# A change to a kernel

A Trainium2 kernel in raw Bass. Each change is traced through the code before it is run; then its result is given, and at the end why.

## The inputs

From the reference program:

~~~python
D_MODEL = 1024
BATCH = 1
SEQ = 256
DEPTH = 1
MIX_WIDTH = D_MODEL
FNET_WIDTH = MIX_WIDTH // 2
FNET_GROUPS = 4
FNET_GROUP_DIM = FNET_WIDTH // FNET_GROUPS
HEAD_DIM = 64
N_Q_HEADS = (MIX_WIDTH - FNET_WIDTH) // HEAD_DIM
N_KV_HEADS = 2
GQA_GROUP = N_Q_HEADS // N_KV_HEADS
ATTN_WIDTH = N_Q_HEADS * HEAD_DIM
KV_WIDTH = N_KV_HEADS * HEAD_DIM
IN_WIDTH = FNET_WIDTH + ATTN_WIDTH + 2 * KV_WIDTH
D_FF = 2752
GRID_W = 64
AXIS_DIM = HEAD_DIM // 2
ROPE_THETA = 10000.0
Q_BLOCK = 128
EPS = 1e-6
DEPTH_2 = 2
N_A = DEPTH_2 // 2
N_B = DEPTH_2 - N_A
CONV_W = 3
N_HEADS = 8
HEAD_DIM_2 = D_MODEL // N_HEADS
BLOCK = 256
TOPK = 3
Q_CHUNK = 32
ROT_DIM = HEAD_DIM_2 // 4
ROPE_THETA_2 = 500000.0
MEM_LEN = 256
MEM_HEADS = 4
MEM_HEAD_DIM = D_MODEL // MEM_HEADS
D_FF_2 = ((8 * D_MODEL + 3 * 256 - 1) // (3 * 256)) * 256
_drawn_inputs = setup_inputs
def setup_inputs(seed=0):
    out = dict(first_inputs(seed))
    for name, value in second_inputs(seed + 1).items():
        if name != "x":
            out[name + "_2"] = value
    return out
def setup_inputs(seed=0):
    import zlib
    import numpy as np
    out = dict(_drawn_inputs(seed))
    spreads = {}
    factors = {'fnet_b': 2.73,
     'q_norm': 8.0,
     'k_norm': 8.0,
     'norm_mem_2': 8.0,
     'norm_memkv_2': 8.0,
     'norm_ffn_2': 3.566,
     'norm_final_2': 2.799,
     'kv_norm_2': 8.0}
    for name, (base, spread) in spreads.items():
        noise = np.random.default_rng([zlib.crc32(name.encode()), seed]).standard_normal(out[name].shape)
        drawn = base * np.exp(spread * noise) if base else spread * noise
        out[name] = __import__('jax').numpy.asarray(drawn.astype(out[name].dtype))
    for name, factor in factors.items():
        out[name] = (out[name] * factor).astype(out[name].dtype)
    return out
~~~

## The kernel

This version passes the check below. Parts that the changes do not touch are left out, as marked.

~~~python
from contextlib import ExitStack
import numpy as np
import concourse.bass as bass
from concourse import mybir
F32 = mybir.dt.float32
F32R = mybir.dt.float32r
I32 = mybir.dt.int32
ALU = mybir.AluOpType
ACT = mybir.ActivationFunctionType
AX = mybir.AxisListType
P = 128
S = 256
# ... lines 13 to 24 left out
GQ_DIM, MEM_DIM, MOBA_DIM = 64, 256, 128
GQ_HEADS = 10
# ... lines 27 to 39 left out
ADD = {n: i for i, n in enumerate(ADDS)}
DOWNS = {n: i for i, n in enumerate(a for a in ADDS if a.startswith("down"))}
# ... lines 42 to 63 left out
PAIR, OUT, EMPTIED, REST, RESTS, TAKEN = {}, {}, {}, {}, [], {}
_taken = 0
_count, _emptied = {"drained": 0, "copied_out": 0}, {}
for _name, _pairs in PAIRS:
    for _j, _p in enumerate(_pairs):
# ... lines 69 to 79 left out
            _emptied[_p] = ("taken", _taken)
        if _name not in NARROW:
            REST[_name, _j] = len(RESTS)
            RESTS.append((_name, _j))
AHEAD = {"gqa": 1, "mem0": 5, "moba": 5, "mem1": 5}
O0, O1 = ("o", 0), ("o", 1)
PIECES = {
    "gqa": {0: ([(1, 0, 4)], [(1, 4, 7)], [(1, 7, 8), (2, 0, 2)]), 1: ([], [(2, 2, 6)], [(2, 6, 8), (3, 0, 1)]),
            2: ([], [(3, 1, 5)], [(3, 5, 8)]), 3: ([], [(O0, 0, 4)], [(O0, 4, 6), (O1, 0, 2)], [(O0, 6, 7), (O1, 2, 7)])},
    "mem0": {0: ([(5, 0, 4)], [(5, 4, 8), (6, 0, 3)]), 1: ([], [(6, 3, 8), (7, 0, 1)]), 2: ([], [(7, 1, 8)]),
             3: ([], [(O0, 0, 4), (O1, 0, 2)], [(O1, 2, 4), (O0, 4, 6)])},
    "moba": {0: ([(5, 0, 8), (6, 0, 8)], [(7, 0, 8)]), 1: ([], [(8, 0, 8)]), 2: ([], [(9, 0, 8)]), 3: ([], [(10, 0, 7)]),
             4: ([], [(10, 7, 8), (11, 0, 6)]), 5: ([], [(11, 6, 8), (12, 0, 5)]), 6: ([], [(12, 5, 8), (13, 0, 4)]),
             7: ([], [(13, 4, 8), (O0, 0, 3)], [(O0, 3, 7)])},
# ... lines 94 to 100 stand in the diff
ROPES = [p for p in MOBA if p[0] in "qk"]
VECTORS = [("ffn1_norm", KB), ("mix_norm", KB), ("ffn2_norm", KB), ("final_norm", KB), ("norm_mix0", KB),
           ("norm_mix1", KB), ("norm_mem0", KB), ("norm_mem1", KB), ("norm_memkv0", KB), ("norm_memkv1", KB),
           ("norm_ffn0", KB), ("norm_ffn1", KB), ("norm_final", KB), ("kv_norm", KB), ("conv_w", 3 * KB),
           ("fnet_b", 4), ("q_norm", 1), ("k_norm", 1)]
CONSTS = [("head_ones", 2), ("ident", P), ("axial_cos", S), ("axial_sin", S), ("causal", P), ("inv_freq", 1)]
FOURIER = [("dft_feature", 2 * P), ("dft_cos", NT * S), ("dft_sin", NT * S)]
def columns(table):
    at, out = 0, {}
    for name, n in table:
        out[name] = (at, at + n)
        at += n
    return out, at
VCOL, NV = columns(VECTORS)
CCOL, NC = columns(CONSTS)
FCOL, NF = columns(FOURIER)
SUMS = ["x0", "mem", "mix", "ffn2", "mix0", "mem0", "ffn0", "mix1", "mem1", "ffn1", "final"]
SUM = {n: i for i, n in enumerate(SUMS)}
FOLDED = [n for n in SUMS if n != "final"]
FOLD = {n: i for i, n in enumerate(FOLDED)}
SPREADS = ["x0", "mem", "mix", "ffn2", "mix0", "mix0 first", "ffn0", "mix1", "ffn1", "final"]
SPREAD_AT = {n: i + 1 for i, n in enumerate(SPREADS)}
OPERANDS = ["x0", "memkv0", "mix", "ffn2", "mix0", "mem0", "ffn0", "memkv1", "kv", "mix1", "mem1", "ffn1"]
OPERAND = {n: i for i, n in enumerate(OPERANDS)}
# ... lines 125 to 139 left out
def program(nc, weights, x_t, mem_t, vectors, consts, fourier, fnet_w, positions, out_t):
    ctx = ExitStack()
    with ctx:
        def sb(name, shape, dt=F32):
            return ctx.enter_context(nc.sbuf_tensor(name, shape, dt))
        def sem(name):
            return ctx.enter_context(nc.semaphore(name))
# ... lines 147 to 151 left out
        mn = sb("mn", [P, KB, 2, S], F32R)
# ... lines 153 to 157 left out
        con = sb("con", [P, NC])
# ... lines 159 to 163 left out
        pos = m_cos[:].bitcast(I32)
# ... lines 165 to 173 left out
        col_x = sb("col_x", [P, NT])
        col_m = sb("col_m", [P, NT])
        col_1 = sb("col_1", [P, NT])
        q_scale = sb("q_scale", [P, 2, NT])
        z_s = sb("z_s", [P, 2, S + 2])
        gu_s = [scratch[:, 2 * i:2 * i + 2, :] for i in range(3)]
        probs = [scratch[:, 2 * i:2 * i + 2, :] for i in range(2)]
        probs_t = [scratch[:, 4 + 2 * i:6 + 2 * i, :] for i in range(2)]
        conv_s = [scratch[:, 0:2, :], scratch[:, 2:4, :]]
        value_parts = h[:, KB:2 * KB].rearrange("p a b s -> p (a b s)").rearrange("p (l t d) -> p l t d", l=2, t=NT)
        turned_parts = [h[:, 2 * KB + 2 * i:2 * KB + 2 * i + 2] for i in range(2)]
        weighted = scratch[:, 0, :]
        wide = scratch[:, 0:5, :].rearrange("p a (b r) -> p (a b) r", r=P)
        tap_s = scratch[:, 4:6, :]
# ... lines 188 to 193 stand in the diff
        acc = [bank[:, 4 + i, :].rearrange("p (a s) -> p a s", a=2) for i in range(4)]
        stat = acc[3]
        feat = bank[:, 2 * B, :].rearrange("p (a s) -> p a s", a=2)
        seq = [bank[:, 2 * B + 1, :].rearrange("p (a s) -> p a s", a=2), acc[3]]
        mixed_s = [scratch[:, 4 + g, :] for g in range(4)]
        cos_table = [v_s[:, 0, P:2 * P]] + [v_s[:, 1, g * P:(g + 1) * P] for g in range(1, 4)]
        sin_table = [f_w[:, g, :] for g in range(4)]
        def pair_banks(name, j):
            return bank[:, 2 * PAIR[name, j]:2 * PAIR[name, j] + 2, :]
        def v(name, i=0):
            if name == "gain2":
                return gain2[:, i:i + 1]
            a = VCOL[name][0] + i
            return vec[:, a:a + 1]
        def c(name):
            a, b = CCOL[name]
            return con[:, a:b]
        def both(t, n=2, rows=P):
            return t.rearrange("p (o s) -> p o s", o=1).to_broadcast([rows, n, S])
        def rows_of(tile, k0, k1):
            return tile.rearrange("p (m k) c -> p m k c", m=2)[:, :, k0:k1, :]
        def pair(b):
            return slice(2 * b, 2 * b + 2)
        landed = [sem(f"weights_landed{i}") for i in range(RING)]
        start_landed = [sem(f"start_landed{i}") for i in range(2 * KP + 2)]
        gain_landed = sem("gain_landed")
        start_hi, start_lo = sem("start_hi"), sem("start_lo")
# ... lines 221 to 226 stand in the diff
        tile_done = sem("tile_done")
        taken, rest_copied, drained, copied_out = sem("taken"), sem("rest_copied"), sem("drained"), sem("copied_out")
        acc_done = sem("acc_done")
        gated, whole, h_rounded, h_split = sem("gated"), sem("whole"), sem("h_rounded"), sem("h_split")
        added, six_added = sem("added"), sem("six_added")
        halved, lows_taken, mean_whole, root_taken = (sem(n) for n in ("halved", "lows_taken", "mean_whole", "root_taken"))
        rounded, split_done = sem("rounded"), sem("split_done")
        squared, folded, summed = sem("squared"), sem("folded"), sem("summed")
        factor, spread, spread_taken = sem("factor"), sem("spread"), sem("spread_taken")
        linked = sem("linked")
        trig_ready, trig_done = sem("trig_ready"), sem("trig_done")
        qk_widened = sem("qk_widened")
        qk_squared, qk_sum, qk_root, qk_spread, qk_normed, qk_done = (
            sem(n) for n in ("qk_squared", "qk_sum", "qk_root", "qk_spread", "qk_normed", "qk_done"))
        v_turned, v_copied = sem("v_turned"), sem("v_copied")
# ... lines 242 to 247 stand in the diff
                             "a_rounded", "a_split"))
        z_whole, tap_begun, tap_whole, tap_scaled = (sem(n) for n in ("z_whole", "tap_begun", "tap_whole", "tap_scaled"))
        y_whole, y_rounded, y_split = sem("y_whole"), sem("y_rounded"), sem("y_split")
        x_scaled = sem("x_scaled")
        head_turned = sem("head_turned")
        out_gained, out_ready, stored = sem("out_gained"), sem("out_ready"), sem("stored")
        EMPTIES = {"added": added, "drained": drained, "copied_out": copied_out, "taken": taken}
# ... lines 255 to 261 stand in the diff
            for u in range(t % RING, t + 1, RING):
                down = next((d for d in DOWNS if FIRST[d] <= u < FIRST[d] + COUNT[d]), None)
                n += 0 if u < RING else 4 if down in SHORT and u - FIRST[down] in HALVED else 2 if down else 1
            return 16 * n
        def plan(kind):
            units = []
            for n in range(UNITS[kind]):
                if kind == "moba":
                    units.append(dict(q=[q_t[:, n, :]], k=[k_t[:, n, :]], v=[v_s[:, :, n * P:(n + 1) * P]],
                                      rows=slice(0, P), blocks=(n, n + 1), causal=True, v_tile=MOBA.index(("v", n // 2))))
                else:
                    parts = PARTS[kind]
                    units.append(dict(q=[q_t[:, 2 * n + i, :] for i in range(2)],
                                      k=[k_t[:, 2 * n + i, :] for i in range(2)],
                                      v=[v_s[:, :, (2 * n + i) * P:(2 * n + i + 1) * P] for i in range(2)],
                                      rows=slice(0, P), blocks=(2 * n, 2 * n + 2), causal=False,
                                      qk_tile=max(parts.index(p) for p in (("q", n), ("k", n)) if p in parts),
                                      v_tile=parts.index(("v", n))))
            return units
        def ended(kind, n, i):
            return [piece[0] for piece in PIECES[kind][n][i] if piece[-1] == KB]
        block = ctx.enter_context(nc.Block())
        @block.sync
        def _(sp):
            for b in range(KP):
                if b:
                    sp.dma_start(x[:, pair(b), :], x_t[:, pair(b), :]).then_inc(x_landed[b], 16)
                for t in range(2):
                    sp.dma_start(rows_of(raw[t][:], 2 * b, 2 * b + 2),
                                 rows_of(weights[t], 2 * b, 2 * b + 2)).then_inc(start_landed[2 * b + t], 16)
            for i in range(2):
# ... lines 293 to 300 stand in the diff
                    sp.dma_start(raw[t % RING][:], weights[t]).then_inc(landed[t % RING], 16)
            def down_tiles(n):
                t0 = FIRST[f"down{n}"]
                for i in range(FF // 2):
                    slot = (t0 + i) % RING
                    sp.wait_ge(weight_lo, t0 + i - RING + 1)
                    for half, (d, u) in enumerate(DOWN_HALVES[2 * i:2 * i + 2]):
                        dst = raw[slot][:, 8 * half:8 * half + 8, :].rearrange("p (k m) c -> p k m c", k=2)
                        src = weights[t0 + u].rearrange("p (k m) c -> p k m c", k=2)[:, :, 4 * d:4 * d + 4, :]
                        if f"down{n}" in SHORT and u == FF // 2 - 1:
                            sp.dma_start(dst[:, 0], src[:, 0]).then_inc(landed[slot], 16)
                            for r in UPPER, LOWER:
                                sp.dma_start(dst[r, 1], src[UPPER, 1]).then_inc(landed[slot], 16)
# ... lines 314 to 319 stand in the diff
                              ("dft_sin", v_s[:, 1, 512:1024])):
                a, b = FCOL[name]
                sp.dma_start(dst, fourier[:, a:b]).then_inc(fourier_landed, 16)
            sp.dma_start(f_w, fnet_w).then_inc(fourier_landed, 16)
            tiles(4 * RING, FIRST["down0"])
            down_tiles(0)
            tiles(FIRST["w_in"], FIRST["down1"])
            down_tiles(1)
            tiles(FIRST["conv_in"], FIRST["gu2"] + 4)
            sp.wait_ge(a_scores, UNIT0["mem0"] + UNITS["mem0"])
            sp.dma_start(mem, mem_t).then_inc(mem_landed, 16)
            tiles(FIRST["gu2"] + 4, FIRST["down2"])
            down_tiles(2)
            tiles(FIRST["moba"], FIRST["down3"])
            down_tiles(3)
            for b in range(KP):
                sp.wait_ge(out_ready, b + 1)
                sp.dma_start(out_t[:, pair(b), :], work[:, pair(b), :]).then_inc(stored, 16)
            sp.wait_ge(stored, 16 * KP)
# ... lines 339 to 354 left out
        def _(pe):
# ... lines 356 to 467 left out
            def sums(name, ks=None):
                pe.wait_ge(ones_set, 2)
                if SUM[name]:
                    pe.wait_ge(spread_taken, SUM[name])
                at = acc[0] if name == "final" else stat
                blocks = [0] if name in FOLD else [0, 4, 5, 6, 7] if name == "final" else list(range(KB))
                if name in FOLD:
                    pe.wait_ge(folded, FOLD[name] + 1)
                if name == "final":
                    pe.wait_ge(halved, 1)
                for k in blocks[slice(*ks) if ks else slice(None)]:
                    if name not in FOLD and k % 2 == 0 and (k or name != "final"):
                        pe.wait_ge(squared, KP * SUM[name] + k // 2 + 1)
                    if name == "final" and k == KB - 1:
                        pe.wait_ge(squared, KP * SUM[name] + KP + 1)
                    for n in range(NT):
                        mm = pe.matmul(at[:, 0, n:n + 1], work[:, k, n * P:(n + 1) * P],
                                       weigh[:, k, 0:1], start=k == 0 and n == 0, stop=k == blocks[-1], skip_group_check=True)
                if not ks or ks[1] == len(blocks):
                    mm.then_inc(summed, 1)
            def both_sums():
                pe.wait_ge(spread_taken, SUM["mix0"])
                pe.wait_ge(folded, FOLD["mix0"] + 1)
                for i, src in enumerate((work[:, 0, :], weighted)):
                    for n in range(NT):
                        mm = pe.matmul(stat[:, 0, 2 * n + i:2 * n + i + 1], src[:, n * P:(n + 1) * P], weigh[:, 0, 0:1],
# ... lines 494 to 499 stand in the diff
                mm.then_inc(spread, 1)
            def spread_factor(name):
                spread_column(col_m if name == "mem" else col_x, SPREAD_AT[name], 1, acc[0] if name == "final" else stat)
            def norm(name, start=False):
                if start:
# ... lines 505 to 517 stand in the diff
                outs = [pair_banks("gu0", t) for t in range(2)]
                for p in range(KP):
                    final = p == KP - 1
                    for t in range(2):
                        pe.wait_ge(*((weight_hi, t + 1) if final else (start_hi, 2 * p + t) if p or t else (first_hi, 1)))
                        for k in (2 * p, 2 * p + 1):
                            if t == 0 and k == 0:
                                pe.wait_ge(first_split, 1)
                            elif t == 0 and (k == 1 or k % 2 == 0):
                                pe.wait_ge(split_done, p + 1)
                            for m in range(2):
                                with_hi(outs[t][:, m, :], wt[t][:, 0, m * KB + k, :], xn[:, k], k == 0)
                    for t in range(2):
                        pe.wait_ge(*((weight_lo, t + 1) if final else (start_lo, 2 * p + t + 1)))
                        for k in (2 * p, 2 * p + 1):
# ... lines 533 to 536 left out
            def gate_up(n, name):
                phase = f"gu{n}"
                t0 = FIRST[phase]
                tables = {j: {2: lambda i=i: feature_table(i)} for i, j in enumerate(TABLES_AT)} if n == 0 else {}
# ... lines 541 to 553 left out
            def down(n_ffn, norm_name, beside={}):
                name = f"down{n_ffn}"
                t0 = FIRST[name]
                def rows_at(half0, ks):
                    return [(8 * half0 + 4 * n, k) for n, k in enumerate(ks)]
                def turned_run(i, rows, d):
                    w = wt[(t0 + i) % RING]
                    blocks = [(at + m, k, bank[:, 2 * PAIR[name, 2 * d + m // 2] + m % 2, :]) for at, k in rows for m in range(4)]
                    pe.wait_ge(weight_lo, t0 + i + 1)
                    for at, k, out in blocks:
                        with_rest(out, w[:, 1, at, :], h[:, k], False)
                    for at, k, out in blocks:
                        mm = with_hi(out, w[:, 0, at, :], h[:, k], False)
                    return mm
                def run(i, rows, d, ms, fresh=False, final=None):
                    w = wt[(t0 + i) % RING]
                    blocks = [(at + m, k, m, bank[:, 2 * PAIR[name, 2 * d + m // 2] + m % 2, :])
                              for at, k in rows for m in ms]
                    for at, k, m, out in blocks:
                        if k == FF - 1 and name in SHORT:
                            pe.matmul(out[:, 0:S], w[:, 0, at, :], h[:, k, 0, :], start=False, stop=False, skip_group_check=True)
                        else:
                            with_hi(out, w[:, 0, at, :], h[:, k], k == 0)
                    if fresh:
                        pe.wait_ge(weight_lo, t0 + i + 1)
                    for at, k, m, out in blocks:
                        mm = with_rest(out, w[:, 1, at, :], h[:, k], k == final)
# ... lines 581 to 583 left out
                def final_run(i):
                    w, out = wt[(t0 + i) % RING], bank[:, 2 * PAIR[name, 3] + 1, 0:S]
                    blocks = [(4 * n + 3, k) for n, k in enumerate(range(FF - 4, FF))]
                    pe.wait_ge(lows_taken, 1)
                    for at, k in blocks:
                        for part in range(2):
                            pe.matmul(out, w[:, 0, at, :], h[:, k, part, :], start=False, stop=False, skip_group_check=True)
                    for at, k in blocks:
                        mm = pe.matmul(out, w[:, 1, at, :], h[:, k, 0, :], start=False, stop=k == FF - 1, skip_group_check=True)
# ... lines 593 to 634 left out
            def part(kind, j, ks=(0, KB), **more):
                what = PARTS[kind][j][0]
                t, out = FIRST[kind] + j, banks_for(kind, j, ks[0] == 0)
                if kind == "moba":
                    src = h[:, KB:2 * KB] if what == "q" else mn if what == "m" else xn
                else:
                    src = xn if what == "q" else mn
# ... lines 642 to 652 left out
            def grouped_scores(p):
# ... lines 654 to 656 left out
                for t in range(NT):
                    for i, rows in enumerate(halves):
                        mm = pe.matmul(acc[i][:, t, :], q_t[rows, p, t * P:(t + 1) * P], gk_t[rows, :], start=True, stop=True)
                mm.then_inc(a_scores, 2)
            def grouped_attention(ready):
                def turn(u):
# ... lines 663 to 665 left out
                    for t in range(NT):
                        for kt in range(NT):
                            mm = pe.transpose(acc[2][:, kt, t * P:(t + 1) * P], probs[u % 2][:, t, kt * P:(kt + 1) * P], c("ident"))
                    mm.then_inc(a_turned, 1)
                pe.wait_ge(f_whole, 3)
                for p in range(4):
# ... lines 672 to 683 left out
                    for kt in range(NT):
                        for i, rows in enumerate(halves):
# ... lines 686 to 690 left out
            def attention(kind, ready):
# ... lines 692 to 710 left out
                for n, a in enumerate(units):
# ... lines 712 to 717 left out
                    for t in range(NT):
                        for kt in range(t + 1 if a["causal"] else NT):
                            mm = pe.transpose(acc[2][:, kt, t * P:(t + 1) * P], probs[u % 2][:, t, kt * P:(kt + 1) * P],
                                              c("ident"))
# ... lines 722 to 728 left out
                    if kind in MEMORY_UNIT0:
# ... lines 730 to 732 left out
                        for i in range(2):
                            cols = slice((2 * n + i) * P, (2 * n + i + 1) * P)
                            for at, (pv, pp) in enumerate(((0, 0), (0, 1), (1, 0))):
                                for kt in range(NT):
                                    mm = pe.matmul(acc[3][:, i, :], value_parts[:, pv, kt, cols], pt[:, pp, kt, :], start=at == kt == 0,
                                                   stop=at == 2 and kt == NT - 1, skip_group_check=True)
                    for i, val in enumerate(a["v"] if kind == "moba" else ()):
# ... lines 740 to 751 left out
            down(0, "mem", {1: lambda: sums("mem"), 4: lambda: spread_factor("mem")})
            pe.wait_ge(const_landed, CONST_DMAS)
            qk_sq = [work[:, 4, :], work[:, 5, :], work[:, 6, :], scratch[:, 6, :], scratch[:, 7, :]]
            def head_sum(b, t):
                at = GQ_HEADS * t + 2 * b
                pe.wait_ge(qk_squared, (b + 1) // 2 + 1)
                mm = pe.matmul(stat[:, 0, at:at + 2], qk_sq[b][:, t * P:(t + 1) * P], c("head_ones"), start=True, stop=True)
# ... lines 759 to 765 left out
            def head_factors():
                pe.wait_ge(qk_widened, 1)
                for b in range(GQ_HEADS // 2):
                    for t in range(NT):
                        at = GQ_HEADS // 2 * t + b
                        mm = pe.transpose(acc[(b + 1) // 2][:, (b + 1) % 2, t * P:(t + 1) * P], wide[:, at, :], c("ident"))
                    if b in (0, 2, 4):
                        mm.then_inc(qk_spread, 1)
            def feature_sums(g):
# ... lines 775 to 777 left out
                for n in range(NT):
                    for i, table in enumerate((cos_table, sin_table)):
# ... lines 780 to 786 left out
            for n in range(NT):
                mm = pe.transpose(acc[3][:, 0, n * P:(n + 1) * P], gv_t[:, n * P:(n + 1) * P], c("ident"))
# ... lines 789 to 810 left out
            for j in range(COUNT["conv_in"]):
                square_tile(FIRST["conv_in"] + j, banks_for("conv_in", j), xn, ready=operand("mix0") if j == 0 else None,
                            cuts=() if j else (4, 6), late=None if j else KP * OPERAND["mix0"],
                            beside={1: {5: both_sums}, 2: {1: lambda: spread_factor("mix0")}, 3: {1: lambda: spread_column(col_1, SPREAD_AT["mix0 first"], 0)}}.get(j, {}))
# ... lines 815 to 833 left out
            down(3, "ffn1", {FF // 2 - 1: lambda: sums("final", (0, 1))})
            sums("final", (1, 5))
            for i in range(KEEP):
                pe.matmul(stat[:, 1, 0:P], ones[:], ones[:], start=True, stop=True)
            spread_factor("final")
        @block.scalar
        def _(act):
# ... lines 841 to 843 left out
            act.activation(small[:, 0, 0, :], ones[:, 0:NT], ACT.Copy)
            def split(t):
# ... lines 846 to 849 left out
                act.activation(wt[t % RING][:, 0], raw[t % RING][:], ACT.Copy).then_inc(weight_hi, 1)
            def after(t):
                split(t + RING)
            def rest(name, j, col=None, factors=0):
# ... lines 854 to 857 left out
                if col is None:
                    act.activation(rest_s[i % 3][:], src, ACT.Copy).then_inc(rest_copied, 1)
                else:
                    act.wait_ge(factor, factors)
                    for n in range(NT):
                        e = act.activation(rest_s[i % 3][:, n, :], src[:, n, :], ACT.Copy, scale=col[:, n:n + 1])
                    e.then_inc(rest_copied, 1)
            def rest_part(kind, j):
                what, i = PARTS[kind][j]
                if kind == "moba":
                    src = pair_banks(kind, j)
                    if what == "q":
                        act.wait_ge(tile_done, FIRST[kind] + j + 1)
                        act.activation(q_t[:, pair(i), :], src[:, :, 0:S], ACT.Copy).then_inc(copied_out, 1)
                    elif what == "v":
                        act.wait_ge(tile_done, FIRST[kind] + j + 1)
                        act.wait_ge(factor, SPREAD_AT["mix1"])
                        for n in range(NT):
                            e = act.activation(v_s[:, n, 2 * P * i:2 * P * (i + 1)], src[:, n, 0:S], ACT.Copy, scale=col_x[:, n:n + 1])
# ... lines 877 to 881 left out
            def round_pair(b, src, gain, dst):
                for k in range(2 * b, 2 * b + 2):
                    e = act.activation(dst[:, k, 0, :], src[:, k, :], ACT.Copy, scale=v(gain, k))
# ... lines 885 to 903 left out
            def table_out(i):
                act.wait_ge(table_made, i + 1)
                if i == 0:
                    act.activation(cos_table[0], bank[:, 6, 0:P], ACT.Copy)
                    act.activation(v_s[:, 1, P:4 * P], bank[:, 6, P:4 * P], ACT.Copy).then_inc(table_copied, 1)
                else:
                    act.activation(f_w.rearrange("p g d -> p (g d)"), bank[:, 6, :], ACT.Copy).then_inc(table_copied, 1)
            def gate_up(n):
                phase = f"gu{n}"
                t0 = FIRST[phase]
                for j in range(FF):
                    if j == 0:
                        rest(phase, 0)
                        after(t0)
                        rest(phase, 1)
                        after(t0 + 1)
                    elif j > 1:
                        rest(phase, j)
                        after(t0 + j)
                    gate = gu_s[j % 3][:, 0, :]
                    out_of(act, phase, j)
# ... lines 925 to 930 stand in the diff
                        if j == 3:
                            act.wait_ge(mem_landed, 16)
                            act.wait_ge(summed, SUM["mem"])
                        square_pair(j - 3, mem)
            def gained(k0, k1):
                for k in range(k0, k1):
                    e = act.activation(q_t[:, k, :], x[:, k, :], ACT.Copy, scale=v("norm_final", k))
                return e
            def down(n, gain, name, at_3=None):
                write = f"down{n}"
                t0 = FIRST[write]
                for i in range(FF // 2 - 2):
                    after(t0 + i)
                    if i == 2 and at_3:
# ... lines 945 to 960 left out
            def grouped_attention(group_rounded):
# ... lines 962 to 969 left out
                def turned(u):
# ... lines 971 to 975 left out
                    act.activation(probs_t[u % 2], acc[2], ACT.Copy).then_inc(a_turned_copied, 1)
# ... lines 977 to 982 left out
                for p in range(4):
# ... lines 984 to 996 left out
                    act.activation(h[:, 4 + p, 0, :], acc[3][:, 0, :], ACT.Copy).then_inc(a_rounded, 2)
# ... lines 998 to 1000 left out
            def attention(kind):
# ... lines 1002 to 1019 left out
                def value_rounded(n):
                    out_of(act, kind, units[n]["v_tile"])
                    cols = slice(2 * n * P, 2 * (n + 1) * P)
                    act.activation(value_parts[:, 0, :, cols], v_s[:, :, cols], ACT.Copy).then_inc(v_rounded, 1)
# ... lines 1024 to 1028 left out
                for n, a in enumerate(units):
# ... lines 1030 to 1036 left out
                    if a["causal"]:
                        act.activation(probs_t[u % 2][:, 0, :], acc[2][:, 0, :], ACT.Copy)
                        act.activation(probs_t[u % 2][:, 1, P:S], acc[2][:, 1, P:S], ACT.Copy).then_inc(a_turned_copied, 1)
                    else:
                        act.activation(turned_parts[u % 2][:, 0], acc[2], ACT.Copy).then_inc(a_turned_copied, 1)
# ... lines 1042 to 1049 left out
                    act.activation(h[a["rows"], b0:b1, 0, :], acc[3][a["rows"], 0:b1 - b0, :], ACT.Copy).then_inc(a_rounded, 1)
                later(len(units) - 1)
            def start(i, tile, k0, k1, whole_tile):
                act.wait_ge(start_landed[i], 16)
                act.activation(rows_of(wt[tile][:, 0], k0, k1), rows_of(raw[tile][:], k0, k1),
                               ACT.Copy).then_inc(weight_hi if whole_tile else start_hi, 1)
            act.wait_ge(gain_landed, 16)
            act.wait_ge(x_landed[0], 16)
            for k, told in enumerate((first_rounded, rounded)):
                act.activation(xn[:, k, 0, :], x[:, k, :], ACT.Copy, scale=v("ffn1_norm", k)).then_inc(told, 1)
# ... lines 1060 to 1073 left out
            def memory_operand(gain):
                for b in range(KP):
                    round_pair(b, mem, gain, mn)
# ... lines 1077 to 1085 left out
            act.activation(wide.rearrange("p n (h r) -> p (n h) r", h=2),
                           root[:, 1, :].rearrange("p (n o) -> p n o", o=1).to_broadcast([P, 2 * GQ_HEADS, GQ_DIM]),
                           ACT.Copy).then_inc(qk_widened, 1)
            def features_copied(g):
# ... lines 1090 to 1092 left out
                act.activation(probs[g % 2], feat, ACT.Copy).then_inc(f_feat_copied, 1)
# ... lines 1094 to 1096 left out
            act.activation(v_s[:, :, 0:P], acc[3][:, 0, :].rearrange("p (t d) -> p t d", t=NT), ACT.Copy).then_inc(v_copied, 1)
            def even_copied(g):
                act.wait_ge(f_seq, g + 1)
                act.activation(mixed_s[g][:, 0:P + 1], seq[g % 2][:, 0, 0:P + 1], ACT.Copy).then_inc(f_even_copied, 1)
# ... lines 1101 to 1122 left out
            for p in range(KP):
                for m in range(2):
# ... lines 1125 to 1130 left out
                    act.activation(tap_s[:, m, :], z_s[:, m, 2:S + 2], ACT.Copy, scale=v("conv_w", 2 * KB + k)).then_inc(tap_begun, 1)
# ... lines 1132 to 1134 left out
                act.activation(h[:, pair(p), 0, :], tap_s, ACT.Copy).then_inc(y_rounded, 1)
# ... lines 1136 to 1176 left out
        def _(dve):
# ... lines 1178 to 1182 left out
            def split(t):
# ... lines 1184 to 1186 left out
                dve.tensor_tensor(wt[t % RING][:, 1], raw[t % RING][:], wt[t % RING][:, 0].bitcast(F32),
                                  ALU.subtract).then_inc(weight_lo, 1)
            def after(t):
                split(t + RING - 1)
            def rest_pair(name, b, src, gain, dst):
                dve.wait_ge(rounded, KP * OPERAND[name] + b + 1)
                for k in range(2 * b, 2 * b + 2):
                    e = dve.scalar_tensor_tensor(dst[:, k, 1, :], src[:, k, :], v(gain, k), dst[:, k, 0, :].bitcast(F32),
                                                 ALU.mult, ALU.subtract)
# ... lines 1196 to 1278 left out
            def factors(name, col, at=stat):
                dve.wait_ge(summed, SUM[name] + 1)
                link(dve.tensor_scalar(root[:, 0, 0:NT], at[:, 0, 0:NT], 1.0 / D, EPS, ALU.mult, ALU.add))
# ... lines 1282 to 1301 left out
            def gate_up(n, name):
# ... lines 1303 to 1310 left out
                def scaled_halves(j):
# ... lines 1312 to 1316 left out
                    for m, r in enumerate((UPPER, LOWER)):
# ... lines 1318 to 1324 left out
                def rest(j):
                    rows, i = (LOWER, 0) if n < 2 and j == FF - 1 else (slice(0, P), 1)
                    dve.wait_ge(h_rounded, FF * n + j + 1)
                    dve.tensor_tensor(h[rows, j, i, :], gu_s[j % 3][rows, 0, :], h[rows, j, 0, :].bitcast(F32),
                                      ALU.subtract).then_inc(h_split, 1)
# ... lines 1330 to 1332 left out
                whole_of(phase, 0, gu_s[0], taken)
                after(t0 + 1)
                spread_to(name, r_x)
                factored(0)
                for j in range(FF):
                    short = n < 2 and j == FF - 1
                    if short:
                        scaled_halves(j)
                    elif j:
                        scaled_tile(j)
                    if j == 0 or j > 2:
                        after(t0 + max(j, 2))
                    multiplied(j)
                    if j:
# ... lines 1347 to 1352 stand in the diff
                t0 = FIRST[write]
                for i in range(FF // 2 - 1):
                    after(t0 + i)
                    if i in between:
                        between[i]()
                    if i in (6, 7):
                        add_pair(write, i - 6, scale)
                    if i in (7, 8) and gain:
                        rest_pair(name, i - 7, x, gain, xn)
                if told == "mix0":
                    weigh_pair(0)
                    weigh_pair(1)
                if told in FOLD:
                    fold(told, 1)
                if not gain:
# ... lines 1368 to 1370 left out
                    home, low = x[:, KB - 1, :], bank[:, 2 * PAIR[write, 3] + 1, S:2 * S]
# ... lines 1372 to 1389 left out
            def part(kind, j):
# ... lines 1391 to 1394 left out
                if what == "v":
                    col, src, at = col_m if of_memory else col_x, pair_banks(kind, j), REST[kind, j]
                    dve.wait_ge(rest_copied, at + 1)
                    for n in range(NT):
                        e = dve.scalar_tensor_tensor(v_s[:, n, 2 * P * i:2 * P * (i + 1)], src[:, n, 0:S], col[:, n:n + 1],
                                                     rest_s[at % 3][:, n, :], ALU.mult, ALU.add)
# ... lines 1401 to 1420 left out
            def grouped_attention():
# ... lines 1422 to 1443 left out
                for p in range(4):
# ... lines 1445 to 1455 left out
                    dve.tensor_tensor(h[:, 4 + p, 1, :], acc[3][:, 0, :], h[:, 4 + p, 0, :].bitcast(F32),
                                      ALU.subtract).then_inc(a_split, 2)
# ... lines 1458 to 1460 left out
            def attention(kind):
# ... lines 1462 to 1485 left out
                def rest(n):
# ... lines 1487 to 1489 left out
                    dve.tensor_tensor(h[a["rows"], b0:b1, 1, :], acc[3][a["rows"], 0:b1 - b0, :],
                                      h[a["rows"], b0:b1, 0, :].bitcast(F32), ALU.subtract).then_inc(a_split, 1)
# ... lines 1492 to 1501 left out
                def value_rest(n):
                    cols = slice(2 * n * P, 2 * (n + 1) * P)
                    dve.wait_ge(v_rounded, MEMORY_UNIT0[kind] + n + 1)
                    dve.tensor_tensor(value_parts[:, 1, :, cols], v_s[:, :, cols], value_parts[:, 0, :, cols].bitcast(F32),
                                      ALU.subtract).then_inc(v_split, 1)
                def turned_rest(n):
                    u = u0 + n
                    dve.wait_ge(a_turned_copied, u + 1)
                    dve.tensor_tensor(turned_parts[u % 2][:, 1], acc[2], turned_parts[u % 2][:, 0].bitcast(F32),
                                      ALU.subtract).then_inc(a_turned_split, 1)
# ... lines 1512 to 1533 left out
            def start(tile, k0, k1, sem_hi, count, sem_lo):
                dve.wait_ge(sem_hi, count)
                dve.tensor_tensor(rows_of(wt[tile][:, 1], k0, k1), rows_of(raw[tile][:], k0, k1),
                                  rows_of(wt[tile][:, 0], k0, k1).bitcast(F32), ALU.subtract).then_inc(sem_lo, 1)
            dve.wait_ge(start_landed[0], 16)
            dve.tensor_copy(rows_of(wt[0][:, 0], 0, 2), rows_of(raw[0][:], 0, 2)).then_inc(first_hi, 1)
            dve.wait_ge(gain_landed, 16)
            for k, told, done in ((0, first_rounded, first_split), (1, rounded, split_done)):
                dve.wait_ge(told, 1)
                dve.scalar_tensor_tensor(xn[:, k, 1, :], x[:, k, :], v("ffn1_norm", k), xn[:, k, 0, :].bitcast(F32),
                                         ALU.mult, ALU.subtract).then_inc(done, 1)
            start(0, 0, 2, first_hi, 1, start_lo)
            start(1, 0, 2, start_hi, 1, start_lo)
            for b in range(1, KP):
                rest_pair("x0", b, x, "ffn1_norm", xn)
                for t in range(2):
                    start(t, 2 * b, 2 * b + 2, *((start_hi, 2 * b + t, start_lo) if b < KP - 1 else (weight_hi, t + 1, weight_lo)))
            for b in range(1, KP):
                fold("x0", b)
            start(2, 0, KB // 2, start_hi, 2 * KP - 2, start_lo)
            dve.wait_ge(const_landed, CONST_DMAS)
            factors("x0", col_x)
            start(2, KB // 2, KB, weight_hi, 3, weight_lo)
            dve.wait_ge(vec_landed, 16)
            a, b = VCOL["final_norm"][0], VCOL["norm_mix0"][0]
            dve.tensor_tensor(gain2[:], vec[:, a:a + KB], vec[:, b:b + KB], ALU.mult)
            dve.tensor_tensor(weigh[:, :, 1], vec[:, a:a + KB], vec[:, a:a + KB], ALU.mult)
            gate_up(0, "x0")
            def memory_rest(name, gain):
                for b in range(KP):
                    rest_pair(name, b, mem, gain, mn)
            def memory_factors():
                factors("mem", col_m)
            def memory_spread():
                memory_rest("memkv0", "norm_memkv0")
                spread_to("mem", r_m)
            down(0, "mix_norm", "mix", 0.5, {1: memory_factors, 3: memory_spread})
            factors("mix", col_x)
            after(FIRST["w_in"])
            spread_to("mix", r_x)
            def head_group(g):
                return q_t[:, 5:6, :] if g == 0 else q_t[:, 2 * g - 2:2 * g, :]
            def head_norm(g):
                inv = acc[0][:, 1:2, :] if g == 0 else acc[g]
                dve.wait_ge(qk_spread, g + 1)
                dve.scalar_tensor_tensor(head_group(g), head_group(g), v("q_norm" if g else "k_norm"), inv,
                                         ALU.mult, ALU.mult).then_inc(qk_normed, 1)
            def head_rope(g):
                part_t, n = head_group(g), 1 if g == 0 else 2
                partner = work[:, 4:4 + n, :]
                dve.wait_ge(qk_normed, g + 1)
                if g:
                    dve.wait_ge(qk_done, g)
                link(dve.stream_shuffle(partner, part_t, HALVES_SWAPPED))
                dve.tensor_tensor(part_t, part_t, both(c("axial_cos"), n), ALU.mult)
                link(dve.tensor_tensor(partner, partner, both(c("axial_sin"), n), ALU.mult))
                dve.tensor_tensor(part_t, part_t, partner, ALU.add).then_inc(qk_done, 1)
            def group_whole(g):
                y, odd = mixed_s[g], seq[g % 2][:, 1, 1:P]
                dve.wait_ge(f_even_copied, g + 1)
                link(dve.tensor_tensor(y[:, S - 1:P:-1], y[:, 1:P], odd, ALU.subtract))
                dve.tensor_tensor(y[:, 1:P], y[:, 1:P], odd, ALU.add).then_inc(f_whole, 1)
            def group_rest(g):
                dve.wait_ge(f_rounded, g + 1)
                dve.scalar_tensor_tensor(h[:, g, 1, :], mixed_s[g], v("fnet_b", g), h[:, g, 0, :].bitcast(F32),
                                         ALU.add, ALU.subtract).then_inc(f_split, 1)
# ... lines 1600 to 1632 left out
            def trig():
                turn, red, quarter = scratch[0:32, 5, :], scratch[0:32, 6, :], scratch[0:32, 7, :]
                freq = con[0:32, CCOL["inv_freq"][0]:CCOL["inv_freq"][1]]
                link(dve.tensor_copy(turn, pos))
                link(dve.tensor_scalar(red, turn, freq, None, ALU.mult))
                link(dve.tensor_scalar(turn, red, 1.0 / TWO_PI, ROUND, ALU.mult, ALU.add))
                link(dve.tensor_scalar(turn, turn, ROUND, None, ALU.subtract))
# ... lines 1640 to 1659 left out
            for p in range(KP):
# ... lines 1661 to 1687 left out
                dve.tensor_tensor(h[:, pair(p), 1, :], tap_s, h[:, pair(p), 0, :].bitcast(F32), ALU.subtract).then_inc(y_split, 1)
# ... lines 1689 to 1767 left out
def constants():
# ... lines 1769 to 1784 left out
    table = dict(
        dft_feature=np.concatenate([cf, sf], 1), dft_cos=by_tile(cs * ortho), dft_sin=by_tile(-ss * ortho),
        head_ones=(i[:, None] // GQ_DIM == np.arange(2)[None]), ident=np.eye(P), axial_cos=np.cos(ang), axial_sin=sign * np.sin(ang),
        causal=np.where(i[:, None] >= i[None], 0.0, -1e30), inv_freq=freq)
    return [np.concatenate([np.asarray(table[n], np.float32) for n, _ in names], axis=1) for names in (CONSTS, FOURIER)]
def kernel(**inputs):
# ... lines 1791 to 1832 left out
    consts, fourier = constants()
    arrays = {
        "weights": weights, "x_t": feature_major(a["x"][0]), "mem_t": feature_major(a["mem_2"][0]),
        "vectors": np.ascontiguousarray(np.concatenate([by_block(vec[n]) for n, _ in VECTORS], axis=1)),
        "consts": consts, "fourier": fourier,
        "fnet_w": np.ascontiguousarray(a["fnet_w"].transpose(1, 0, 2)),
        "positions": np.ascontiguousarray(np.broadcast_to(a["positions_2"].astype(np.int32), (32, S))),
# ... lines 1840 to 1847 left out
~~~

## The check

Each version is built for the chip and then run in the instruction-level simulator with its race detector on. The run must end, and the outputs must be finite and agree with the reference within bounds. A version can fail by a data race, a semaphore race, a deadlock, NaN or inf, wrong values, a read of memory that it has not written, or a refusal by the build. The simulator fills memory that was never written with NaN and refuses most reads of bytes that still belong to an earlier tile.

## Change 1, to the kernel above

~~~diff
--- before.py
+++ after.py
@@ -94,7 +94,7 @@
     "mem1": {0: ([(5, 0, 8), (6, 0, 2)], [(6, 2, 8), (7, 0, 8)]), 1: ([], [(8, 0, 8)]),
              2: ([], [(9, 0, 8)]), 3: ([], [(O0, 0, 4), (O1, 0, 2)], [(O1, 2, 4), (O0, 4, 6)])},
 }
-TABLES_AT, TABLES_OUT = (14, 18), (15, 18)
+TABLES_AT, TABLES_OUT = (16, 20), (17, 20)
 OUTPUT = {"gqa": "w_out", "mem0": "mem_o0", "moba": "moba_o", "mem1": "mem_o1"}
 BEGUN = {OUTPUT[kind]: {j[1]: k1 for steps in units.values() for step in steps for j, _, k1 in step if j in (O0, O1)}
          for kind, units in PIECES.items()}
@@ -188,6 +188,8 @@
         mem = k_t[:]
         gv_t, gk_t, f_w = q_t[:, 4, :], q_t[:, 5, :], q_t[:, 6:8, :].rearrange("p a (b d) -> p (a b) d", d=P)
         dft_feature = v_s[:, 0, 2 * P:4 * P]
+        feature_parts = mn[:, 2, :, :]
+        weight_parts = [mn[:, i, :, :].rearrange("p a s -> p (a s)") for i in range(2)]
         dft_cos = v_s[:, 0, 512:1024].rearrange("p (t s) -> p t s", t=NT)
         dft_sin = v_s[:, 1, 512:1024].rearrange("p (t s) -> p t s", t=NT)
         bank = ctx.enter_context(nc.psum_tensor("bank", [P, 8, 2 * S], F32))
@@ -221,6 +223,7 @@
         first_hi, first_rounded, first_split = sem("first_hi"), sem("first_rounded"), sem("first_split")
         x_landed = [sem(f"x_landed{b}") for b in range(KP)]
         vec_landed, mem_landed, const_landed = sem("vec_landed"), sem("mem_landed"), sem("const_landed")
+        ident_landed = sem("ident_landed")
         fourier_landed = sem("fourier_landed")
         ones_set, pads_set = sem("ones_set"), sem("pads_set")
         weight_hi, weight_lo = sem("weight_hi"), sem("weight_lo")
@@ -242,6 +245,7 @@
         f_feat, f_feat_copied, f_seq, f_even_copied, f_whole, f_rounded, f_split = (
             sem(n) for n in ("f_feat", "f_feat_copied", "f_seq", "f_even_copied", "f_whole", "f_rounded", "f_split"))
         table_made, table_copied = sem("table_made"), sem("table_copied")
+        feature_rounded, feature_split = sem("feature_rounded"), sem("feature_split")
         v_rounded, v_split, a_turned_split = sem("v_rounded"), sem("v_split"), sem("a_turned_split")
         a_scores, a_max, a_exp, a_probs, a_turned, a_turned_copied, a_out, a_rounded, a_split = (
             sem(n) for n in ("a_scores", "a_max", "a_exp", "a_probs", "a_turned", "a_turned_copied", "a_out",
@@ -255,7 +259,7 @@
         def out_of(engine, name, j):
             by, count = OUT[name, j]
             engine.wait_ge(EMPTIES[by], count)
-        CONST_DMAS = 2 * 16
+        CONST_DMAS = 3 * 16
         FOURIER_DMAS = 4 * 16
         def landings(t):
             n = 0
@@ -293,8 +297,7 @@
                 a, b = i * KB // 2, (i + 1) * KB // 2
                 sp.dma_start(rows_of(raw[2][:], a, b), rows_of(weights[2], a, b)).then_inc(start_landed[2 * KP + i], 16)
             sp.dma_start(vec[:, KB:NV], vectors[:, KB:NV]).then_inc(vec_landed, 16)
-            sp.dma_start(con[:], consts).then_inc(const_landed, 16)
-            sp.dma_start(pos, positions).then_inc(const_landed, 16)
+            sp.dma_start(c("ident"), consts[:, CCOL["ident"][0]:CCOL["ident"][1]]).then_inc(ident_landed, 16)
             def tiles(t0, t1):
                 for t in range(t0, t1):
                     sp.wait_ge(weight_lo, t - RING + 1)
@@ -314,6 +317,10 @@
                         else:
                             sp.dma_start(dst, src).then_inc(landed[slot], 16)
             tiles(RING, 2 * RING)
+            rest_of = CCOL["axial_cos"][0]
+            sp.dma_start(con[:, rest_of:NC], consts[:, rest_of:NC]).then_inc(const_landed, 16)
+            sp.dma_start(c("head_ones"), consts[:, 0:CCOL["head_ones"][1]]).then_inc(const_landed, 16)
+            sp.dma_start(pos, positions).then_inc(const_landed, 16)
             sp.dma_start(mem, mem_t).then_inc(mem_landed, 16)
             tiles(2 * RING, 4 * RING)
             for name, dst in (("dft_feature", v_s[:, 0, 256:512]), ("dft_cos", v_s[:, 0, 512:1024]),
@@ -494,6 +501,7 @@
                                        start=i == n == 0, stop=i == 1, skip_group_check=True)
                 mm.then_inc(summed, 1)
             def spread_column(col, count, half, at=stat):
+                pe.wait_ge(ident_landed, 16)
                 pe.wait_ge(factor, count)
                 for t in range(NT):
                     mm = pe.transpose(at[:, half, t * P:(t + 1) * P], col[:, t:t + 1].to_broadcast([P, P]), c("ident"))
@@ -505,13 +513,14 @@
                     return {2: {1: lambda: sums(name), 7: lambda: spread_factor(name)}}
                 if name not in SPREAD_AT:
                     return {1: {1: lambda: sums(name)}}
-                return {1: {1: lambda: sums(name)}, 2: {3: lambda: spread_factor(name)}}
+                return {1: {2: lambda: sums(name)}, 2: {4: lambda: spread_factor(name)}}
             def feature_table(i):
-                pe.wait_ge(fourier_landed, FOURIER_DMAS)
+                pe.wait_ge(feature_split, 2)
                 if i:
                     pe.wait_ge(table_copied, i)
-                pe.matmul(bank[:, 6, :], dft_feature[:, i * P:(i + 1) * P], f_w.rearrange("p g d -> p (g d)"), start=True,
-                          stop=True).then_inc(table_made, 1)
+                for at, (a, b) in enumerate(((0, 0), (0, 1), (1, 0))):
+                    mm = pe.matmul(bank[:, 6, :], feature_parts[:, a, i * P:(i + 1) * P], weight_parts[b], start=at == 0, stop=at == 2)
+                mm.then_inc(table_made, 1)
             def turned_tile(n, j):
                 return j % 2 == 1 and j >= (15 if n == 0 else 7)
             def first_tiles():
@@ -925,6 +934,10 @@
                     act.activation(gate, gate, ACT.Silu).then_inc(gated, 1)
                     act.wait_ge(whole, FF * n + j + 1)
                     act.activation(h[:, j, 0, :], gate, ACT.Copy).then_inc(h_rounded, 1)
+                    if n == 0 and j == TABLES_AT[0] - 4:
+                        act.wait_ge(fourier_landed, FOURIER_DMAS)
+                        act.activation(feature_parts[:, 0, :], dft_feature, ACT.Copy).then_inc(feature_rounded, 1)
+                        act.activation(weight_parts[0], f_w.rearrange("p g d -> p (g d)"), ACT.Copy).then_inc(feature_rounded, 1)
                     if n == 0 and j in TABLES_OUT:
                         table_out(TABLES_OUT.index(j))
                     if n == 0 and 3 <= j < 3 + KP:
@@ -1347,6 +1360,12 @@
                         rest(j - 1)
                     if n == 0 and 5 <= j < 4 + KP:
                         fold("mem", j - 4)
+                    if n == 0 and j == TABLES_AT[0] - 3:
+                        dve.wait_ge(feature_rounded, 2)
+                        dve.tensor_tensor(feature_parts[:, 1, :], dft_feature, feature_parts[:, 0, :].bitcast(F32),
+                                          ALU.subtract).then_inc(feature_split, 1)
+                        dve.tensor_tensor(weight_parts[1], f_w.rearrange("p g d -> p (g d)"), weight_parts[0].bitcast(F32),
+                                          ALU.subtract).then_inc(feature_split, 1)
                 rest(FF - 1)
             def down(n, gain, name, scale, between={}):
                 write, told = f"down{n}", "mix1" if name == "kv" else name
~~~

### Trace

**Step 1. The hunks, in order.**
- `TABLES_AT, TABLES_OUT` move from (14, 18), (15, 18) to (16, 20), (17, 20).
- New views of `mn`: `feature_parts` is block 2, [128, 2, 256]; `weight_parts` are blocks 0 and 1, each [128, 512].
- New semaphore `ident_landed`.
- New semaphores `feature_rounded`, `feature_split`.
- `CONST_DMAS` rises from 32 to 48.
- SP: the early `con` and `pos` DMAs go; an early DMA of `ident` alone replaces them.
- SP: after `tiles(RING, 2 * RING)` come three DMAs that each add 16 to `const_landed`: axial/causal/frequency columns, `head_ones`, `pos`.
- PE: `spread_column` waits on `ident_landed`.
- PE: one variant of `norm` shifts its slots; `feature_table` becomes three matmuls into bank 6.
- ACT: at j = 12 of `gate_up(0)` it waits `FOURIER_DMAS` and rounds into `mn`.
- DVE: at j = 13 it subtracts into `mn`.

**Step 2. Shapes and the constant columns.** `dft_feature` is `v_s[:, 0, 256:512]`, 256 columns, equal to `feature_parts[:, 0, :]`. `f_w` flattens to 4 × 128 = 512, equal to a weight part. `CONSTS` puts `head_ones` at 0:2, `ident` at 2:130, `axial_cos` from 130. The three transfers into `con` cover 0:2, 2:130 and 130:NC, with no gap or overlap. 3 × 16 = 48 matches `CONST_DMAS`, and only the full 48 is awaited at the printed waits.

**Step 3. What is RING?** The moved DMAs now sit behind `tiles(RING, 2 * RING)`, so the value matters. The start loads `weights[0]` and `weights[1]` into `raw[0]`, `raw[1]`, and `weights[2]` into `raw[2]`. The next tile load printed is `tiles(RING, ...)`. `raw[2]` as a third slot needs RING of at least 3, and tile 3 has no other load, so RING = 3. DVE agrees: `gate_up` opens with `after(t0 + 1)`, that is `split(t0 + RING)`, the first tile that `start` does not cover.

**Step 4. Can SP reach the moved DMAs?** In `tiles`, each trip does `sp.wait_ge(weight_lo, t - RING + 1)` before its DMA.
- t = 3: waits `weight_lo` ≥ 1.
- t = 4: waits `weight_lo` ≥ 2.
- t = 5: waits `weight_lo` ≥ 3.

Only after t = 5 does SP issue `sp.dma_start(con[:, rest_of:NC], ...)`, `c("head_ones")` and `pos`. So all three increments of `const_landed` stand behind `weight_lo` = 3.

**Step 5. Who gives `weight_lo` its third count?** The printed increments are DVE's `start(..., weight_lo)` and DVE's `split`. By hand through the DVE prologue:
- The loop `for b in range(1, KP)` uses `start_lo`, except at b = KP − 1, where t = 0 and t = 1 give `weight_lo` = 1 and 2.
- `fold("x0", b)` follows, with no `weight_lo` in its arguments.
- `start(2, 0, KB // 2, start_hi, 2 * KP - 2, start_lo)` increments `start_lo`, not `weight_lo`.
- Next stands `dve.wait_ge(const_landed, CONST_DMAS)`.
- Then `factors("x0", col_x)`.
- Then `start(2, KB // 2, KB, weight_hi, 3, weight_lo)`, which would give 3.

The third count therefore comes after the wait for 48 on `const_landed`. The diff leaves that DVE wait where it was; in the passing version its two DMAs were issued before `tiles` was called.

**Step 6. Does anything break the circle?** SP is stopped at t = 5 on `weight_lo` ≥ 3. DVE is stopped at `const_landed` ≥ 48 with `weight_lo` at 2. A wait on SP holds all later SP DMAs, because, as the Trainium skill's DMA page says, a semaphore wait happens on the issuing sequencer before dispatch. `const_landed` can only be 0, since its three increments are in those later DMAs. Could another engine, in the unprinted lines, add to `weight_lo`? The counts leave no room: PE waits `weight_lo, t + 1` for each tile, and the DVE increments already give exactly one per tile (0, 1, 2, then `split(3)`), so an extra increment would let a wait pass early in the passing kernel. The circle closes: SP waits for DVE, DVE waits for SP. It does not depend on timing.

**Step 7. The other engines.** PE's `spread_column` now asks only for `ident_landed`, whose DMA precedes `tiles`, so the identity columns are there in time. But `spread_column` also does `pe.wait_ge(factor, count)`, and `factor` comes from DVE's `factors`, behind the stopped wait. PE therefore stops as well once it needs the x0 factors or `weight_lo` 3. The added `ident` wait leaves the DVE wait untouched.

**Step 8. The feature split, had it been reached.** ACT's wait for 64 on `fourier_landed` at j = 12: the four DMAs are issued after `tiles(6, 12)` and so before tile 12 is loaded, which ACT needs by then. DVE at j = 13 waits `feature_rounded` ≥ 2, and ACT reaches it at j = 12 after `h_rounded`. PE waits `feature_split` ≥ 2 at j = 16. ACT overwrites `f_w` only after `table_made` 2, which follows every read of `f_w`. `memory_operand` reuses `mn` on ACT in its later program order, after that same wait; DVE's later writes of `mn` wait on `rounded`. No fault is seen there.

**Step 9. Bank 6 with the later table.** The second table is copied out by ACT at j = 20. The stat bank is 7, and `spread_factor("mem")` still uses it at trip 4 of `down(0)`. That spread waits on a factor that DVE makes after `rest(FF - 1)`, hence after ACT's j = 21. A pair holding banks 6 and 7 therefore could begin only after the copy. The pair allocation lines are left out, so this rests on that inference, and it does not decide the verdict.

**Step 10. Weighing.** One fault is certain on every schedule and is met in the prologue: SP's trip t = 5 needs `weight_lo` = 3, which DVE gives only after `const_landed` = 48, which SP issues only after t = 5. The feature tables' values and bank use come much later and are not reached. The forecast is that the run hangs on this cycle of waits.

Verdict before the run: it deadlocks (chance of passing: 2 in 100).

### Result

The version deadlocked.

~~~text
DeadlockException: Deadlock detected!
simulate(): machine quiescent with 34 timeline(s) still parked — deadlock:
  core 0 I-10742: parked on SemWait { wait: SyncWait { sync_type: semaphore, id: 125, ant_name: Some("const_landed"), wait_mode: sem_ge_imm, wait_value: Some(48), wait_reg: None }, receive_overhead_ns: 11 }
  core 0 I-548: parked on SemWait { wait: SyncWait { sync_type: semaphore, id: 155, ant_name: Some("spread_taken"), wait_mode: sem_ge_imm, wait_value: Some(5), wait_reg: None }, receive_overhead_ns: 8 }
  core 0 I-703: parked on SemWait { wait: SyncWait { sync_type: semaphore, id: 153, ant_name: Some("factor"), wait_mode: sem_ge_imm, wait_value: Some(1), wait_reg: None }, receive_overhead_ns: 29 }
  core 0 I-72: parked on SemWait { wait: SyncWait { sync_type: semaphore, id: 131, ant_name: Some("weight_lo"), wait_mode: sem_ge_imm, wait_value: Some(3), wait_reg: None }, receive_overhead_ns: 0 }
  core 0 I-8849: parked on SemWait { wait: SyncWait { sync_type: 
~~~

## Trying a fix

Steps 4 to 6 found this fault: the message's `const_landed` wait for 48 is DVE's, its `weight_lo` wait for 3 is SP's at t = 5, and `factor` 1 starves behind DVE. The repair must give `weight_lo` 3 before waiting for the constants.

~~~diff
--- before.py
+++ after.py
@@ -1571,7 +1571,7 @@
                 fold("x0", b)
             start(2, 0, KB // 2, start_hi, 2 * KP - 2, start_lo)
-            dve.wait_ge(const_landed, CONST_DMAS)
             factors("x0", col_x)
             start(2, KB // 2, KB, weight_hi, 3, weight_lo)
+            dve.wait_ge(const_landed, CONST_DMAS)
             dve.wait_ge(vec_landed, 16)
             a, b = VCOL["final_norm"][0], VCOL["norm_mix0"][0]
~~~

DVE now gives `weight_lo` 3 first, so SP passes t = 5 and issues all three constant transfers without another wait; the later wait for 48 can end. `factors` shows no constant read in its printed lines, and PE guards the identity with `ident_landed`. The remaining risks are an early reader of `con` in left-out lines and a later hidden fault around the feature tables' use of `mn` or bank 6. Passing is likely. Chance of passing: 85 in 100.

The patched version passed the check.

The run confirms that DVE's wait after the third count ends; the patched version was not run on a chip. The patch cures the fault and keeps every part of the change. As before the change, this wait stands ahead of the first gate tiles: DVE cannot begin `gate_up(0, "x0")` until all three transfers have landed, although the printed DVE uses of `con` come later. Whether a later place for the wait would serve rests on left-out lines. The try's "must" is too strong: issuing the three transfers before trip t = 5 would also open the circle, since trip t = 4 needs only `weight_lo` 2 (not run).

## Why change 1 failed

A wait may not stand on an engine ahead of an instruction of the same engine that the issuer needs before it can issue the awaited transfers. The rule comes from the code's order of waits. Before the change, both constant DMAs were issued before `tiles` was called, so the same DVE wait was harmless. The DMA page of the Trainium skill adds that a semaphore wait is held on the issuing sequencer before dispatch, so a chip would hang as well (not run).

The trace in hindsight. Steps 4 to 6 decided it, and their counts hold on a recount. Step 7's stop of PE agrees with the parked `factor` wait; the message names no engine for any of its waits, so the engines given above are read from the code. Step 9 rested on the left-out pair allocation, and step 6 inferred that no unprinted line adds to `weight_lo`; the deadlock bears out the latter. The trace named no second fault, and the run showed none. The patched version keeps the feature split and the tables at 16 and 20, which settles steps 8 and 9 for the simulator only.

To carry over. When DMAs move behind a loop that waits on a recycling semaphore, find every wait on their own semaphore and check that none holds back, on its own engine or through another, an instruction that the loop needs before those DMAs.
